# A change to a kernel

A Trainium2 kernel in raw Bass. Each change is traced through the code before it is run; then its result is given, and at the end why.

## The inputs

From the reference program:

~~~python
D_MODEL = 1024
BATCH = 1
SEQ = 256
DEPTH = 2
N_META = 16
CHUNK = 128
D_MIX = D_MODEL
RET_HEADS = 4
RET_DK = 128
RET_DV = 128
RET_WIDTH = RET_HEADS * RET_DV
RET_THETA = 10000.0
DIFF_HEADS = 4
DIFF_D = 64
DIFF_DV = 2 * DIFF_D
DIFF_WIDTH = DIFF_HEADS * DIFF_DV
ROPE_THETA = 500000.0
ROPE_DIMS = DIFF_D // 4
D_FF = 2816
EPS = 1e-6
IN_SIZES = (
    RET_HEADS * RET_DK,
    RET_HEADS * RET_DK,
    RET_WIDTH,
    RET_WIDTH,
    DIFF_HEADS * 2 * DIFF_D,
    DIFF_HEADS * 2 * DIFF_D,
    DIFF_WIDTH,
)
D_IN = sum(IN_SIZES)
DEPTH_2 = 1
GRID_W = 64
CTX_LEN = 256
HEAD_DIM = 64
A_WIDTH = D_MODEL // 4
A_HEADS = A_WIDTH // HEAD_DIM
A_CHUNK = 128
B_WIDTH = D_MODEL // 2
B_HEADS = B_WIDTH // HEAD_DIM
B_KV_HEADS = 2
B_GROUP = B_HEADS // B_KV_HEADS
B_KV_WIDTH = B_KV_HEADS * HEAD_DIM
Q_BLOCK = 128
ROPE_AXIS_DIM = HEAD_DIM // 2
ROPE_BASE = 10000.0
C_WIDTH = D_MODEL // 4
C_HEADS = C_WIDTH // HEAD_DIM
C_CHUNK = 64
MIX_WIDTH = A_WIDTH + B_WIDTH + C_WIDTH
def setup_inputs(seed=0):
    out = dict(first_inputs(seed))
    for name, value in second_inputs(seed + 1).items():
        if name != "x":
            out[name + "_2"] = value
    return out
def setup_inputs(seed=0):
    import zlib
    import numpy as np
    out = dict(_drawn_inputs(seed))
    spreads = {}
    factors = {'ctx_2': 3.681,
     'norm1_w_2': 8.0,
     'b_s_2': 8.0,
     'q_norm_w_2': 8.0,
     'k_norm_w_2': 8.0,
     'hgrn_norm_w_2': 8.0,
     'norm2_w_2': 6.037,
     'b_grp_2': 7.973,
     'b_exp_2': 26.775}
    for name, (base, spread) in spreads.items():
        noise = np.random.default_rng([zlib.crc32(name.encode()), seed]).standard_normal(out[name].shape)
        drawn = base * np.exp(spread * noise) if base else spread * noise
        out[name] = __import__('jax').numpy.asarray(drawn.astype(out[name].dtype))
    for name, factor in factors.items():
        out[name] = (out[name] * factor).astype(out[name].dtype)
    return out
~~~

## The kernel

This version passes the check below. Parts that the changes do not touch are left out, as marked.

~~~python
import math
from contextlib import ExitStack
import numpy as np
import concourse.bass as bass
from concourse import mybir
P = 128
D = 1024
C = D // P
META, SEQ = 16, 256
T = META + SEQ
DEPTH = 2
FF = 2816
F = FF // P
HEADS = 4
# ... lines 15 to 17 left out
SLOT = 2048
NS = 11
GU_SLOTS, DOWN_SLOTS = F, F // 2
IN_SLOTS, OUT_SLOTS = 14, 8
MOD_SLOTS, MOD_MIX = 24, 11
MOD_COLS = SLOT // C
LAYER_SLOTS = 2 * (GU_SLOTS + DOWN_SLOTS) + IN_SLOTS + MOD_MIX + OUT_SLOTS
FFN_SLOTS = GU_SLOTS + DOWN_SLOTS
MIX_SLOTS = IN_SLOTS + MOD_MIX + OUT_SLOTS
HALF = SLOT // 2
PER_ROUND = 2 * NS
HALVES = 2 * FFN_SLOTS
ARENA = 20304
SPLITS = 4
ROUNDS = LAYER_SLOTS // NS
# ... lines 33 to 50 left out
    at = 0
# ... lines 52 to 68 left out
def constants():
# ... lines 70 to 72 left out
        at, n = CON[name]
# ... lines 74 to 101 left out
    parts = []
# ... lines 103 to 123 left out
def build(nc, stream_ffn, stream_in, stream_out, stream_mod, stream_in2, stream_out2, stream_expert,
# ... lines 125 to 127 left out
    with ExitStack() as ctx:
        def sb(name, shape, dt=fp32):
            return ctx.enter_context(nc.sbuf_tensor(name, shape, dt))
        def sem(name):
            return ctx.enter_context(nc.semaphore(name))
        ring = sb("ring", [P, 12 * SLOT])
        ring_at = nc.sbuf_base - 4 * 12 * SLOT
        arena = sb("arena", [P, ARENA])
        arena_at = nc.sbuf_base - 4 * ARENA
# ... lines 137 to 139 left out
        ps = ctx.enter_context(nc.psum_tensor("ps", [P, 8, 512], fp32))
        def cut(tensor, at, *shape):
            n = int(np.prod(shape))
            piece = tensor[:, at:at + n]
            if len(shape) == 1:
                return piece
            names = "abcd"[:len(shape)]
            sizes = dict(zip(names[1:], shape[1:]))
            return piece.rearrange(f"p ({' '.join(names)}) -> p {' '.join(names)}", **sizes)
        def layout(tensor, at, items):
            found = {}
            for name, *shape in items:
                found[name] = cut(tensor, at, *shape)
                at += int(np.prod(shape))
            assert at <= tensor.shape[1], (at, tensor.shape)
            return found
        def V(name, *shape):
            at, n = VEC[name]
            return cut(vec, at, *(shape or (n,)))
        def K(name, *shape):
            at, n = CON[name]
            return cut(con, at, *(shape or (n,)))
        def slot(s, *shape):
            return cut(ring, s * SLOT, *shape)
        def parts(name, byte, *shape):
            n = int(np.prod(shape))
            return cut(nc.alloc_sbuf_tensor_at(name, [P, n], f32r, offset=byte), 0, *shape)
        m = layout(arena, 0, [("h", C, T), ("xn", C, T), ("rest", 1)])
        h, xn = m["h"], m["xn"]
        rest = 2 * C * T
        m = layout(arena, rest, [("hid", F, T), ("gate", 4, T), ("sq", C, T), ("std", T), ("rstd", T)])
        hid, gate_act, sq, std, rstd = m["hid"], m["gate"], m["sq"], m["std"], m["rstd"]
        xn_hi = parts("xn_hi", arena_at + 4 * C * T, C, T)
        xn_lo = parts("xn_lo", arena_at + 4 * (rest + F * T + 4 * T), C, T)
        hid0 = parts("hid0", arena_at + 4 * (rest + F * T + 4 * T + C * T), 2, T)
        w_split = [parts(f"w_split{b}", ring_at + 4 * NS * SLOT if b == 0 else arena_at + 4 * (ARENA - b * SLOT), 2, C, P)
                   for b in range(SPLITS)]
        assert rest + F * T + 4 * T + C * T + 2 * T <= ARENA - (SPLITS - 1) * SLOT
        xn32 = cut(arena, rest + (F - C) * T, C, T)
        m = layout(arena, rest, [
            ("rot", 16, T), ("raw", 4, T), ("rgate", HEADS, T), ("dv", 3, 512), ("rv", 3, 512),
            ("s", 2, 2, T), ("e", 2, 2, T), ("a", 2, T), ("aT", 2, 3, T), ("o", T), ("osq", T),
            ("ostd", T), ("orstd", T), ("retstd", T)])
# ... lines 183 to 194 stand in the diff
                              ("max", 2, 2), ("negmax", 2, 2), ("sum", 2, 2), ("rsum", 2, 2), ("nr", 2)])
        lam_dot, neglam, sub_w = m["lam_dot"], m["neglam"], m["sub"]
        s_max, neg_max, e_sum, e_rsum, neg_r = m["max"], m["negmax"], m["sum"], m["rsum"], m["nr"]
        consts_loaded, tables_loaded, h_loaded, out_stored = sem("consts_loaded"), sem("tables_loaded"), sem("h_loaded"), sem("out_stored")
        slot_full = [sem(f"slot_full{s}") for s in range(NS)]
        slot_done = sem("slot_done")
# ... lines 201 to 206 stand in the diff
        gate_act_ready, gate_up_used = sem("gate_act_ready"), sem("gate_up_used")
        y_ready = sem("y_ready")
        proj_evac, swap_ready, rot_ready, v_evac = (sem(x) for x in ("proj_evac", "swap_ready", "rot_ready", "v_evac"))
        scores_ready, max_ready, exp_ready, attn_ready, attn_turned, attnT_ready = (
            sem(x) for x in ("scores_ready", "max_ready", "exp_ready", "attn_ready", "attn_turned", "attnT_ready"))
        diff_o_ready, diff_sq_ready, diff_sum_ready, diff_std_ready = (
            sem(x) for x in ("diff_o_ready", "diff_sq_ready", "diff_sum_ready", "diff_std_ready"))
        ret_scores_ready, ret_decayed, ret_o_ready, ret_o_evac, ret_mean_ready, ret_centred, ret_sq_ready, ret_var_ready, ret_std_ready = (
            sem(x) for x in ("ret_scores_ready", "ret_decayed", "ret_o_ready", "ret_o_evac", "ret_mean_ready", "ret_centred",
                             "ret_sq_ready", "ret_var_ready", "ret_std_ready"))
        lam_dots_ready, lam_exp_ready = sem("lam_dots_ready"), sem("lam_exp_ready")
        diff_mixed, ret_mixed = sem("diff_mixed"), sem("ret_mixed")
        b0 = 2 * C * T
        m = layout(arena, b0, [("raw2", C, KEYS), ("x2n", C, KEYS), ("z", 4, KEYS), ("k", 4, KEYS), ("t1", 4, KEYS),
# ... lines 221 to 224 left out
        m = layout(arena, 0, [("B", 4, SEQ), ("G", 4, SEQ), ("zv", 4, SEQ), ("kraw", 2, KEYS), ("state", 4, 64)])
        decay_b, decay_g, zv, ak, state = m["B"], m["G"], m["zv"], m["kraw"], m["state"]
        m = layout(ring, NS * SLOT, [("qraw", 4, SEQ), ("vtok", 4, P), ("va", 2, SEQ)])
        aq, av, mlp_v = m["qraw"], m["vtok"], m["va"]
        sq2 = x2n[:, 0:4]
        m = layout(arena, 0, [("std2", KEYS), ("rstd2", KEYS)])
        std2, rstd2 = m["std2"], m["rstd2"]
        scaled2 = cut(arena, at_z, C, KEYS)
        y2 = cut(arena, at_z, C, SEQ)
# ... lines 234 to 257 left out
        R = m
# ... lines 259 to 261 left out
        MOD_AT = 64
# ... lines 263 to 268 left out
        big_full = [sem(f"big_full{b}") for b in range(BIG_SLOTS)]
        mod_row_ready, mod_turned, mod_ready = sem("mod_row_ready"), sem("mod_turned"), sem("mod_ready")
        ctx_loaded, router_loaded, spatial_loaded = sem("ctx_loaded"), sem("router_loaded"), sem("spatial_loaded")
        cc_ready, x_ready, sq2_ready, sq2_used, std2_ready, x2_scaled, x2n_ready = (
            sem(x) for x in ("cc_ready", "x_ready", "sq2_ready", "sq2_used", "std2_ready", "x2_scaled", "x2n_ready"))
        proj2_evac, gates_ready, scans_ready, decays_ready, kd_ready, kd_turned, kdT_ready, states_summed, state_ready, qx_ready = (
            sem(x) for x in ("proj2_evac", "gates_ready", "scans_ready", "decays_ready", "kd_ready", "kd_turned", "kdT_ready",
                             "states_summed", "state_ready", "qx_ready"))
        diff_ready, level_exp_ready, level_ready, gram_ready, gram_used = (
            sem(x) for x in ("diff_ready", "level_exp_ready", "level_ready", "gram_ready", "gram_used"))
        o2_ready, o2_sq_ready, o2_sum_ready, o2_std_ready = (sem(x) for x in ("o2_ready", "o2_sq_ready", "o2_sum_ready", "o2_std_ready"))
        v_ss_ready, v_std_ready, v_normed, mlp_mixed = (sem(x) for x in ("v_ss_ready", "v_std_ready", "v_normed", "mlp_mixed"))
        qk_sq_ready, qk_sum_ready, qk_std_ready, qk_normed, qk_swapped, qk_ready = (
            sem(x) for x in ("qk_sq_ready", "qk_sum_ready", "qk_std_ready", "qk_normed", "qk_swapped", "qk_ready"))
        s2_ready, s2_max_ready, s2_exp_ready, p2_ready, p2_turned, p2T_ready, pv2_ready = (
            sem(x) for x in ("s2_ready", "s2_max_ready", "s2_exp_ready", "p2_ready", "p2_turned", "p2T_ready", "pv2_ready"))
        y2_ready, x2_ready, sq3_ready, sum3_ready, std3_ready, h2_scaled, h2_ready = (
            sem(x) for x in ("y2_ready", "x2_ready", "sq3_ready", "sum3_ready", "std3_ready", "h2_scaled", "h2_ready"))
        logits_ready, gmax_ready, gexp_ready, top_ready, top_exp_ready, chosen_ready, ranks_ready, most_ready = (
            sem(x) for x in ("logits_ready", "gmax_ready", "gexp_ready", "top_ready", "top_exp_ready", "chosen_ready", "ranks_ready", "most_ready"))
        h2_turned, h2t_ready, sel_ready, sel_gate_ready, gathered, xs_ready, e_act_ready, e_hid_ready = (
            sem(x) for x in ("h2_turned", "h2t_ready", "sel_ready", "sel_gate_ready", "gathered", "xs_ready", "e_act_ready", "e_hid_ready"))
        hid_turned, hidT_ready, sel_turned, selT_ready, down_ready, ye_ready, big_done, experts_done, out_ready = (
            sem(x) for x in ("hid_turned", "hidT_ready", "sel_turned", "selT_ready", "down_ready", "ye_ready", "big_done", "experts_done", "out_ready"))
        TAIL = DEPTH * MIX_SLOTS
        N_LEVELS = len(LEVELS) + 2
        UNITS = [(j, hh, i) for j in range(4) for i in range(2) for hh in range(2)]
        ident, ones, half_ones = K("ident"), K("ones"), K("half_ones")
        eps, one = K("eps"), K("one")
        def split_of(i):
# ... lines 299 to 304 stand in the diff
            return cut(ring, j * SLOT + k * HALF, C, P)
        def hid_split(f):
            return (hid0[:, 0], hid0[:, 1]) if f == 0 else (xn_hi[:, (f + 2) % C], xn_lo[:, (f + 2) % C])
        block = ctx.enter_context(nc.Block())
        @block.sync
        def _(sp):
# ... lines 311 to 313 left out
            def fill(s, src):
                sp.dma_start(slot(s, SLOT)[:, :src.shape[-1]], src).then_inc(slot_full[s], 16)
            def split_away(n):
                sp.wait_ge(split_ready, 2 * n + 2)
            with sp.Fori(0, DEPTH) as l:
                used = l * MIX_SLOTS
                for i in range(2):
                    first = (2 * l + i) * FFN_SLOTS
                    for s in range(NS):
                        if i == 0:
                            split_away(first + s)
                        else:
                            sp.wait_ge(slot_done, used + MIX_SLOTS - NS + s + 1)
                        fill(s, stream_ffn[2 * l + i, s, :, :])
                    with sp.Fori(1, FFN_SLOTS // NS) as r:
# ... lines 329 to 333 left out
                    for q in range(MIX_SLOTS):
                        if q < NS:
                            split_away(first + FFN_SLOTS + q)
                        else:
                            sp.wait_ge(slot_done, used + q - NS + 1)
# ... lines 339 to 344 left out
            def tail_fill(q, src):
                if q < NS:
                    split_away(2 * DEPTH * FFN_SLOTS + q)
                else:
                    sp.wait_ge(slot_done, TAIL + q - NS + 1)
# ... lines 350 to 362 left out
            sp.wait_ge(slot_done, TAIL + TAIL_SLOTS)
            def experts(pass_):
                with sp.Fori(0, PAIRS) as pair:
                    for b in range(BIG_SLOTS):
                        sp.wait_ge(big_done, (pass_ * PAIRS + pair) * BIG_SLOTS + b + 1)
                        sp.dma_start(cut(ring, b * BIG, BIG), stream_expert[pair, b, :, :]).then_inc(big_full[b], 16)
# ... lines 369 to 378 left out
        def _(pe):
# ... lines 380 to 382 left out
            def slot_loaded(s, round_):
                pe.wait_ge(slot_full[s], round_ * 16 + 16)
# ... lines 385 to 393 left out
            def ffn(f, n):
                norm_sum(n, sq)
                with pe.Fori(0, GU_SLOTS // NS) as it:
                    for j in range(NS):
                        pe.wait_ge(gate_up_used, f * F + it * NS + j + 1)
                        for k in range(2):
                            i = 2 * j + k
                            pe.wait_ge(split_ready, f * HALVES + it * PER_ROUND + i + 1 + SPLIT_CREDITS)
                            w = w_split[split_of(i)[0]]
                            for c in range(C):
                                if i == 0:
                                    pe.wait_ge(xn_ready, f * C + c + 1)
                                last = product(ps[:, 2 * (j % 4) + k, 0:T], w, c, xn_hi[:, c], xn_lo[:, c], c == 0, c == C - 1)
                            last.then_inc(split_used, 1)
                at = f * HALVES + 2 * GU_SLOTS
                for i in range(F):
                    pe.wait_ge(split_ready, at + i + 1 + SPLIT_CREDITS)
                    pe.wait_ge(hid_split_ready, f * F + i + 1)
                    w = w_split[split_of(i)[0]]
                    hi, lo = hid_split(i)
                    if i == 0:
                        pe.wait_ge(gate_up_used, f * F + F + 2)
                    last_pair = 2 * ((NS - 1) % 4)
                    others = [o for o in range(C) if o not in (last_pair, last_pair + 1)]
                    for o in others + [last_pair, last_pair + 1] if i == 0 else range(C):
                        if i == 0 and o == last_pair:
                            pe.wait_ge(gate_up_used, f * F + F + 3)
                        last = product(ps[:, o, 0:T], w, o, hi, lo, i == 0, i == F - 1)
                        if i == F - 1 and o < C - 1:
                            last.then_inc(y_ready, 1)
                    last.then_inc(split_used, 1)
            def mod_rows(at, q, s, loaded):
                slot_loaded(s, loaded)
# ... lines 427 to 429 left out
                w = slot(s, C, MOD_COLS)
                for c in range(C):
                    last = pe.matmul(ps[32 * (c % 4):32 * (c % 4) + 32, 5, 0:MOD_COLS], cc[:, c], w[:, c], start=c < 4, stop=c >= C - 4)
                last.then_inc(slot_done, 1)
# ... lines 434 to 438 left out
            def mixer(l, n, round_):
                pe.wait_ge(tables_loaded, 16)
                norm_sum(n, msq)
                done = []
                def features(q, tile):
                    slot_loaded(q % NS, round_ + q // NS)
                    w = slot(q % NS, 2, C, P)
# ... lines 446 to 455 stand in the diff
                        pe.wait_ge(proj_evac, l * 20 + i + 1)
                        if i >= 2:
                            pe.wait_ge(rot_ready, l * 16 + i - 1)
                        pe.matmul(ps[:, 4 if i % 2 == 0 else 7, 0:T], K("diff_swap" if i < 8 else "ret_swap"), raw[:, i % 4],
                                  start=True, stop=True).then_inc(swap_ready, 1)
                def values(q, which):
# ... lines 462 to 464 left out
                    for half in range(2):
                        s = (q + half) % NS
                        slot_loaded(s, round_ + (q + half) // NS)
                        w = slot(s, 4, 512)
                        for c in range(4):
                            for t, (t0, nt) in enumerate(TT):
                                k = 4 * half + c
                                bank = (5, 6, 3)[t]
                                last = pe.matmul(ps[0:nt, bank, 0:512], xn[:, k, t0:t0 + nt], w[:, c], start=k == 0, stop=k == C - 1)
                        last.then_inc(slot_done, 1)
# ... lines 475 to 550 left out
                for u in range(12):
# ... lines 552 to 554 left out
                    if u < MOD_MIX:
                        q = IN_SLOTS + u
                        mod_rows(u, l * MOD_MIX + u, q % NS, round_ + q // NS)
# ... lines 558 to 564 left out
                    if u < MOD_MIX:
                        mod_turn(l * MOD_MIX + u)
                    (ret_scores, ret_out, ret_mean)[step](hd)
                ret_var(HEADS - 1)
# ... lines 569 to 582 stand in the diff
                mixer(l, 3 * l + 1, l * ROUNDS + FFN_SLOTS // NS)
                ffn(2 * l + 1, 3 * l + 2)
            norm_sum(3 * DEPTH, sq)
            pe.wait_ge(h_ready, 7 * C)
            def tail_slot(q, *shape):
                slot_loaded(q % NS, DEPTH * ROUNDS + q // NS)
                return slot(q % NS, *shape)
            for q in range(MOD_TAIL):
                mod_rows(1, DEPTH * MOD_MIX + q, q, DEPTH * ROUNDS)
                mod_turn(DEPTH * MOD_MIX + q)
# ... lines 593 to 602 left out
            def features(q, n, together):
# ... lines 604 to 612 left out
                last.then_inc(slot_done, 1)
            def tokens(q, n, tiles_):
# ... lines 615 to 621 left out
                last.then_inc(slot_done, 1)
# ... lines 623 to 742 left out
            for o in range(C):
# ... lines 744 to 746 left out
                last.then_inc(slot_done, 1)
# ... lines 748 to 785 left out
            def experts(pass_):
                gather(pass_ * (PAIRS + 1))
                with pe.Fori(0, PAIRS) as pair:
# ... lines 789 to 816 left out
                    for half in range(2):
# ... lines 818 to 821 left out
                        for f in range(FE // P):
                            for e in range(2):
                                rows = slice(CAP * e, CAP * e + CAP)
                                w = cut(ring, (4 + e) * BIG, FE // P, D)
# ... lines 826 to 839 left out
        def _(act):
            act.wait_ge(consts_loaded, 32)
            act.wait_ge(lam_dots_ready, 1)
            nc.scalar.activation(lam_dot, lam_dot, ACT.Exp).then_inc(lam_exp_ready, 1)
# ... lines 844 to 854 stand in the diff
            def weights_hi(f, round_, j, loaded):
                act.wait_ge(slot_full[j], loaded * 16 + 16)
                for k in range(2):
# ... lines 858 to 865 stand in the diff
                with act.Fori(0, GU_SLOTS // NS) as it:
                    for j in range(NS):
                        nxt = (j + 1) % NS
                        weights_hi(f, it + (j + 1) // NS, nxt, loaded + it + (j + 1) // NS)
                        act.wait_ge(split_used, f * HALVES + it * PER_ROUND + 2 * j + 1 + USED_CREDITS)
                        nc.scalar.activation(gate_act[:, j % 4], ps[:, 2 * (j % 4), 0:T], ACT.Silu).then_inc(gate_act_ready, 1)
                def hidden_hi(i):
                    act.wait_ge(gate_up_used, f * F + i + 1 + 3)
                    if i > 0:
                        act.wait_ge(split_used, f * HALVES + 2 * GU_SLOTS + max(0, i + 1 - C) + USED_CREDITS)
                    nc.scalar.activation(hid_split(i)[0], hid[:, i], ACT.Copy).then_inc(hid_hi_ready, 1)
                for j in range(DOWN_SLOTS):
                    for k in range(2):
                        hidden_hi(2 * j + k)
                    if j + 1 < DOWN_SLOTS:
                        weights_hi(f, 2, j + 1, loaded + 2)
# ... lines 882 to 890 stand in the diff
                            if i >= 4:
                                act.wait_ge(rot_ready, l * 16 + i - 3)
                            nc.scalar.activation(raw[:, i % 4], ps[:, i % 4, 0:T], ACT.Copy).then_inc(proj_evac, 1)
                        else:
                            nc.scalar.activation(rgate[:, i - 16], ps[:, i % 4, 0:T], ACT.Silu).then_inc(proj_evac, 1)
                def values(q, to):
                    act.wait_ge(slot_done, slots + q + 2)
                    for t, (_, nt) in enumerate(TT):
# ... lines 899 to 904 stand in the diff
                values(10, rv)
                for q in range(12, 14):
                    features(q, 2 * q - 8)
                def turned(u):
                    hd, t = divmod(u, 3)
                    t0, nt = TT[t]
                    act.wait_ge(attn_turned, l * 12 + u + 1)
                    if t == 0 and hd >= 2:
                        act.wait_ge(diff_o_ready, l * 4 + hd - 1)
                    full = min(t + 1, 2)
                    copy = nc.scalar.activation(aT_buf[:, hd % 2, 0:full, t0:t0 + nt],
                                                ps[:, 4, 0:full * P].rearrange("p (b i) -> p b i", b=full)[:, :, 0:nt], ACT.Copy)
                    if t == 2:
                        copy = nc.scalar.activation(aT_buf[0:META, hd % 2, 2, t0:t0 + nt], ps[0:META, 4, 2 * P:2 * P + nt], ACT.Copy)
                    copy.then_inc(attnT_ready, 1)
                def diff_evac(hd):
                    act.wait_ge(diff_o_ready, l * 4 + hd + 1)
                    if hd >= 1:
                        act.wait_ge(diff_mixed, l * 4 + hd)
                    nc.scalar.activation(o_buf, ps[:, 6, 0:T], ACT.Copy)
# ... lines 925 to 935 left out
                def ret_evac(hd):
                    act.wait_ge(ret_o_ready, l * 4 + hd + 1)
                    if hd >= 1:
                        act.wait_ge(ret_mixed, l * 4 + hd)
                    nc.scalar.activation(ret_o, ps[:, 7, 0:T], ACT.Copy).then_inc(ret_o_evac, 1)
# ... lines 941 to 947 left out
                for u in range(12):
# ... lines 949 to 951 left out
                    if u < MOD_MIX:
                        mod_evac(slots + IN_SLOTS + u + 1)
                    if u >= 1:
                        turned(u - 1)
                    if hd >= 1 and step == 0:
                        ret_deviation(hd - 1)
                    if step == 2:
                        ret_evac(hd)
                    if u + 1 < 12:
# ... lines 961 to 974 stand in the diff
            act.wait_ge(ctx_loaded, 16)
            for c in range(C):
                act.wait_ge(x_ready, c + 1)
# ... lines 978 to 989 left out
            def evac(q, *copies):
                nonlocal job
                act.wait_ge(slot_done, TAIL + MOD_TAIL + q + 1)
                for to, n, func in copies:
                    nc.scalar.activation(to, ps[:, job % 8, 0:n], func).then_inc(proj2_evac, 1)
# ... lines 995 to 997 left out
            evac(0, (ak[:, 0], KEYS, ACT.Copy), (ak[:, 1], KEYS, ACT.Copy))
            evac(1, (flat(aq[:, 0:2]), 512, ACT.Copy))
            evac(2, (flat(aq[:, 2:4]), 512, ACT.Copy))
# ... lines 1001 to 1013 left out
            nc.scalar.activation(mlp_mix.rearrange("p a b c -> p (a b c)"), ps[:, job % 8, 0:512], ACT.Copy).then_inc(proj2_evac, 1)
            job += 1
            evac(6, (z[:, 2], KEYS, ACT.Copy), (z[:, 3], KEYS, ACT.Copy))
            for i, to in enumerate((a_sin[:, 0:2], a_sin[:, 2:4], k_swapped)):
                act.wait_ge(qk_swapped, i + 1)
                nc.scalar.activation(flat(to), ps[:, job % 8, 0:512], ACT.Copy).then_inc(proj2_evac, 1)
# ... lines 1020 to 1040 left out
            nc.scalar.activation(flat(state), ps[:, 2, 0:SEQ], ACT.Copy).then_inc(state_ready, 1)
# ... lines 1042 to 1061 left out
            for n in range(len(UNITS)):
# ... lines 1063 to 1070 left out
                nc.scalar.activation(aeT[:, n % 2], ps[:, 4 + n % 2, 0:512], ACT.Copy).then_inc(p2T_ready, 1)
# ... lines 1072 to 1087 left out
            nc.scalar.activation(h2t.rearrange("p t d -> p (t d)"), ps[:, 4:8, :].rearrange("p b n -> p (b n)"), ACT.Copy).then_inc(h2t_ready, 1)
            def gathered_tokens(n):
                for half in range(2):
                    act.wait_ge(gathered, 2 * n + half + 1)
                    nc.scalar.activation(xs[:, 4 * half:4 * half + 4], ps[:, 6 + half, 0:512].rearrange("p (c s) -> p c s", s=P), ACT.Copy).then_inc(xs_ready, 1)
            def experts(pass_):
                gathered_tokens(pass_ * (PAIRS + 1))
                with act.Fori(0, PAIRS) as pair:
# ... lines 1096 to 1100 left out
                    nc.scalar.activation(hidT, ps[:, 4, 0:FE].rearrange("p (f s) -> p f s", s=P), ACT.Copy).then_inc(hidT_ready, 1)
                    act.wait_ge(sel_turned, n + 1)
                    nc.scalar.activation(selT, ps[:, 5, 0:SEQ], ACT.Copy).then_inc(selT_ready, 1)
                    act.wait_ge(down_ready, n + 1)
                    nc.scalar.activation(ye[:, 0:512], ps[:, 6, 0:512], ACT.Copy).then_inc(ye_ready, 1)
                    act.wait_ge(big_done, n * BIG_SLOTS + 2 * BIG_SLOTS)
                    nc.scalar.activation(ye[:, 512:D], ps[:, 7, 0:512], ACT.Copy).then_inc(ye_ready, 1)
# ... lines 1108 to 1113 left out
        def _(dve):
# ... lines 1115 to 1133 left out
            def norm(n, std_from, rstd_to):
                dve.wait_ge(std_ready, n + 1)
                nc.vector.reciprocal(rstd_to, std_from)
                dve.drain()
            def normed(n, c, to, by):
                return nc.vector.scalar_tensor_tensor(to[:, c], h[:, c], V("norms")[:, bass.ds(n * C + c, 1)], by, ALU.mult, ALU.mult)
            def residual(ready, scale):
                for o in range(C):
                    ready(o)
                    nc.vector.scalar_tensor_tensor(h[:, o], ps[:, o, 0:T], scale, h[:, o], ALU.mult, ALU.add).then_inc(h_ready, 1)
            def weights_lo(f, round_, j):
                for k in range(2):
                    b, _ = split_of(2 * j + k)
                    dve.wait_ge(hi_ready, f * HALVES + round_ * PER_ROUND + 2 * j + k + 1)
                    nc.vector.tensor_tensor(w_split[b][:, 1], half_of(j, k), w_split[b][:, 0].bitcast(fp32), ALU.subtract).then_inc(split_ready, 1)
            def ffn(f, n):
                weights_lo(f, 0, 0)
                norm(n, std, rstd)
                for c in range(C):
                    if c == 0:
                        normed(n, 0, xn32, rstd).then_inc(xn32_ready, 1)
                    if c + 1 < C:
                        normed(n, c + 1, xn32, rstd).then_inc(xn32_ready, 1)
                    dve.wait_ge(xn_hi_ready, f * C + c + 1)
                    nc.vector.tensor_tensor(xn_lo[:, c], xn32[:, c], xn_hi[:, c].bitcast(fp32), ALU.subtract).then_inc(xn_ready, 1)
                with dve.Fori(0, GU_SLOTS // NS) as it:
                    for j in range(NS):
                        weights_lo(f, it + (j + 1) // NS, (j + 1) % NS)
                        dve.wait_ge(gate_act_ready, f * F + it * NS + j + 1)
                        dve.wait_ge(split_used, f * HALVES + it * PER_ROUND + 2 * j + 2 + USED_CREDITS)
                        to = cut(arena, rest, F * T)[:, bass.ds(it * (NS * T) + j * T, T)]
                        nc.vector.tensor_tensor(to, gate_act[:, j % 4], ps[:, 2 * (j % 4) + 1, 0:T], ALU.mult).then_inc(gate_up_used, 1)
                def hidden_lo(i):
                    dve.wait_ge(hid_hi_ready, f * F + i + 1)
                    hi, lo = hid_split(i)
                    nc.vector.tensor_tensor(lo, hid[:, i], hi.bitcast(fp32), ALU.subtract).then_inc(hid_split_ready, 1)
                dve.drain()
                for j in range(DOWN_SLOTS):
                    for k in range(2):
                        hidden_lo(2 * j + k)
                    if j + 1 < DOWN_SLOTS:
                        weights_lo(f, 2, j + 1)
                def ready(o):
                    if o < C - 1:
                        dve.wait_ge(y_ready, f * (C - 1) + o + 1)
                    else:
                        dve.wait_ge(split_used, f * HALVES + HALVES + USED_CREDITS)
                residual(ready, 0.5)
            def mod_bias(q):
                dve.wait_ge(mod_turned, q + 1)
                to = small[:, bass.ds(MOD_AT + 4 * q, 4)].rearrange("p (o n) -> p o n", n=2)
                bias = V("b_mod")[:, bass.ds(2 * q, 2)].unsqueeze(2).to_broadcast([P, 2, 2])
# ... lines 1186 to 1195 stand in the diff
                    dve.wait_ge(swap_ready, l * 16 + i + 1)
                    nc.vector.tensor_tensor(t_sin[:, i % 2], ps[:, 4 if i % 2 == 0 else 7, 0:T], K(table + "_sin"), ALU.mult)
                    dve.drain()
# ... lines 1199 to 1220 left out
                def diff_norm(hd):
# ... lines 1222 to 1224 left out
                    nc.vector.scalar_tensor_tensor(y[:, 4 + hd], o_buf, sub_w[:, bass.ds(l, 1)], orstd, ALU.mult, ALU.mult).then_inc(diff_mixed, 1)
# ... lines 1226 to 1234 left out
                def ret_norm(hd):
# ... lines 1236 to 1238 left out
                    nc.vector.scalar_tensor_tensor(ret_o, ret_o, V("gn")[:, bass.ds(l * HEADS + hd, 1)], ret_std, ALU.mult, ALU.mult)
                    dve.drain()
                    nc.vector.tensor_tensor(y[:, hd], ret_o, rgate[:, hd], ALU.mult).then_inc(ret_mixed, 1)
                greatest(0)
                for u in range(12):
# ... lines 1244 to 1246 left out
                    if u >= 1:
                        mod_bias(l * MOD_MIX + u - 1)
# ... lines 1249 to 1251 left out
                    if u + 1 < 12:
                        greatest(u + 1)
                    if hd >= 1 and step == 0:
# ... lines 1255 to 1265 stand in the diff
                ffn(2 * l + 1, 3 * l + 2)
            def wide(a, n, m):
                return a.unsqueeze(2).to_broadcast([P, n, m])
# ... lines 1269 to 1271 left out
            nc.vector.reciprocal(rstd, std)
            dve.drain()
            for c in range(C):
                nc.vector.scalar_tensor_tensor(raw2[:, c, 0:SEQ], h[:, c, META:T], V("final")[:, c:c + 1], rstd[:, META:T], ALU.mult, ALU.mult).then_inc(x_ready, 1)
            for q in range(MOD_TAIL):
                mod_bias(DEPTH * MOD_MIX + q)
# ... lines 1278 to 1334 left out
            dve.wait_ge(slot_done, TAIL + MOD_TAIL + IN2_SLOTS)
            nc.vector.memset(S_acc, 0.0)
            def difference(n):
# ... lines 1338 to 1340 left out
                for d in range(2):
                    b = flat(decay_b[:, 2 * d:2 * d + 2]).rearrange("p (b m) -> p b m", m=2 * half)
                    to = flat(lev[:, n % 2, 2 * d:2 * d + 2]).rearrange("p (b m) -> p b m", m=2 * half)
# ... lines 1344 to 1346 left out
            def level(n):
                dve.wait_ge(level_exp_ready, n + 1)
                half = LEVELS[n] if n < len(LEVELS) else P
                for d in range(2):
                    to = lev[:, n % 2, 2 * d:2 * d + 2].rearrange("p i (b s m) -> p i b s m", s=2, m=half)
# ... lines 1352 to 1416 left out
            for o in range(C):
                dve.wait_ge(slot_done, TAIL + MOD_TAIL + IN2_SLOTS + o + 1)
# ... lines 1419 to 1454 left out
            nc.vector.tensor_tensor(R["d"], R["v2"], R["v1"], ALU.subtract).then_inc(top_ready, 1)
# ... lines 1456 to 1524 left out
def lay_out(x, meta_tokens, ffn1_norm, ffn1_w_gate, ffn1_w_up, ffn1_w_down, mix_norm, w_in, ret_gn_w, diff_subln_w,
# ... lines 1526 to 1530 left out
    ffn = np.empty((2 * DEPTH, GU_SLOTS + DOWN_SLOTS, P, SLOT), f)
    for l in range(DEPTH):
        for i, (g, u, d) in enumerate(((ffn1_w_gate, ffn1_w_up, ffn1_w_down), (ffn2_w_gate, ffn2_w_up, ffn2_w_down))):
            to = ffn[2 * l + i]
# ... lines 1535 to 1572 left out
        at, n = VEC[name]
# ... lines 1574 to 1608 left out
~~~

## The check

Each version is built for the chip and then run in the instruction-level simulator with its race detector on. The run must end, and the outputs must be finite and agree with the reference within bounds. A version can fail by a data race, a semaphore race, a deadlock, NaN or inf, wrong values, a read of memory that it has not written, or a refusal by the build. The simulator fills memory that was never written with NaN and refuses most reads of bytes that still belong to an earlier tile.

## Change 1, to the kernel above

~~~diff
--- before.py
+++ after.py
@@ -183,12 +183,21 @@
         rot, raw, rgate, dv, rv = m["rot"], m["raw"], m["rgate"], m["dv"], m["rv"]
         s_buf, e_buf, a_buf, aT_buf = m["s"], m["e"], m["a"], m["aT"]
         o_buf, osq, ostd, orstd, ret_std = m["o"], m["osq"], m["ostd"], m["orstd"], m["retstd"]
+        at = arena_at + 4 * (rest + 28 * T + 6 * 512)
+        mix_hi, mix_lo = parts("mix_hi", at, C, T), parts("mix_lo", at + 4 * C * T, C, T)
+        assert rest + 28 * T + 6 * 512 + 2 * C * T <= ARENA and 4 * T >= HALF
+        tile_split = [(w_split[0][:, 0], w_split[0][:, 1]),
+                      (parts("tile_hi", arena_at + 4 * (rest + 20 * T), C, P), parts("tile_lo", arena_at + 4 * (rest + 24 * T + 3 * 512), C, P))]
+        y_hi, y_lo = parts("y_hi", arena_at + 4 * rest, C, T), parts("y_lo", arena_at + 4 * (rest + C * T), C, T)
+        out_split = [tile_split[0], (parts("out_hi", arena_at + 4 * (rest + 24 * T + 6 * 512), C, P),
+                                     parts("out_lo", arena_at + 4 * (rest + 28 * T + 6 * 512), C, P))]
+        LATE = [HEADS - 1, 2 * HEADS - 1]
+        EARLY = [c for c in range(C) if c not in LATE]
         m = layout(arena, rest + 16 * T, [("sT", DEC), ("o", T), ("osq", T)])
         sT, ret_o, ret_sq = m["sT"], m["o"], m["osq"]
         t_cos, t_sin = s_buf[:, 0], s_buf[:, 1]
-        msq = cut(arena, rest + 16 * T + 8 * T, C, T)
-        mstd = cut(arena, rest + 16 * T + 8 * T + C * T, T)
-        mrstd = cut(arena, rest + 16 * T + 8 * T + C * T + T, T)
+        m = layout(arena, rest + 28 * T + 6 * 512, [("sq", C, T), ("lo", C, T), ("std", T), ("rstd", T)])
+        msq, mstd, mrstd = m["sq"], m["std"], m["rstd"]
         y = xn
         lam_prod = cut(arena, rest, DEPTH, 4, 64)
         m = layout(small, 0, [("lam", DEPTH * 4), ("lam_dot", DEPTH * 2), ("neglam", DEPTH), ("sub", DEPTH),
@@ -201,6 +210,10 @@
         hi_ready, split_ready, split_used = sem("hi_ready"), sem("split_ready"), sem("split_used")
         hid_hi_ready, hid_split_ready = sem("hid_hi_ready"), sem("hid_split_ready")
         xn32_ready, xn_hi_ready = sem("xn32_ready"), sem("xn_hi_ready")
+        y_hi_ready, y_split_ready, out_hi_ready, out_split_ready = (
+            sem(x) for x in ("y_hi_ready", "y_split_ready", "out_hi_ready", "out_split_ready"))
+        mix_hi_ready, mix_split_ready, tile_hi_ready, tile_ready, tile_used = (
+            sem(x) for x in ("mix_hi_ready", "mix_split_ready", "tile_hi_ready", "tile_ready", "tile_used"))
         h_ready = sem("h_ready")
         sq_ready, sumsq_ready, std_ready, xn_ready, mix_in_ready = (
             sem(x) for x in ("sq_ready", "sumsq_ready", "std_ready", "xn_ready", "mix_in_ready"))
@@ -299,6 +312,7 @@
             if i >= PER_ROUND - PER_ROUND % SPLITS or i >= SPLITS:
                 return i % SPLITS, SPLITS
             return i, (PER_ROUND % SPLITS if i < PER_ROUND % SPLITS else SPLITS + PER_ROUND % SPLITS)
+        ROTATED = 2 * HEADS + 2 * HEADS
         USED_CREDITS = SPLITS + PER_ROUND % SPLITS
         SPLIT_CREDITS = PER_ROUND
         def half_of(j, k):
@@ -446,10 +460,21 @@
                     if tile >= 4:
                         pe.wait_ge(proj_evac, l * 20 + tile - 2)
                     for i in range(2):
+                        if tile < ROTATED:
+                            pe.wait_ge(tile_ready, l * ROTATED + tile + i + 1)
                         for c in range(C):
+                            to = ps[:, (tile + i) % 4, 0:T]
+                            if tile >= ROTATED:
+                                last = pe.matmul(to, w[:, i, c], xn[:, c], start=c == 0, stop=c == C - 1)
+                                continue
                             if tile + i == 0:
-                                pe.wait_ge(mix_in_ready, l * C + c + 1)
-                            last = pe.matmul(ps[:, (tile + i) % 4, 0:T], w[:, i, c], xn[:, c], start=c == 0, stop=c == C - 1)
+                                pe.wait_ge(mix_split_ready, l * C + c + 1)
+                            hi, lo = tile_split[i]
+                            pe.matmul(to, hi[:, c], mix_hi[:, c], start=c == 0, stop=False)
+                            pe.matmul(to, hi[:, c], mix_lo[:, c], start=False, stop=False)
+                            last = pe.matmul(to, lo[:, c], mix_hi[:, c], start=False, stop=c == C - 1)
+                        if i == 0 and tile < ROTATED:
+                            last.then_inc(tile_used, 1)
                     last.then_inc(slot_done, 1)
                 def swaps(tile):
                     for i in range(tile, tile + 2):
@@ -569,14 +594,16 @@
                 turn(11)
                 diff_out(HEADS - 1)
                 diff_sum(HEADS - 1)
-                pe.wait_ge(ret_mixed, l * 4 + 4)
-                pe.wait_ge(diff_mixed, l * 4 + 4)
                 for o in range(C):
-                    q = IN_SLOTS + MOD_MIX + o
-                    slot_loaded(q % NS, round_ + q // NS)
-                    w = slot(q % NS, C, P)
-                    for c in range(C):
-                        last = pe.matmul(ps[:, o, 0:T], w[:, c], y[:, c], start=c == 0, stop=c == C - 1)
+                    pe.wait_ge(out_split_ready, l * C + o + 1)
+                    hi, lo = out_split[o % 2]
+                    for n_, c in enumerate(EARLY + LATE):
+                        if o == 0:
+                            pe.wait_ge(y_split_ready, l * C + n_ + 1)
+                        to = ps[:, o, 0:T]
+                        pe.matmul(to, hi[:, c], y_hi[:, c], start=n_ == 0, stop=False)
+                        pe.matmul(to, hi[:, c], y_lo[:, c], start=False, stop=False)
+                        last = pe.matmul(to, lo[:, c], y_hi[:, c], start=False, stop=n_ == C - 1)
                     last.then_inc(slot_done, 1)
             with pe.Fori(0, DEPTH) as l:
                 ffn(2 * l, 3 * l)
@@ -844,11 +871,11 @@
             nc.scalar.activation(cc[:, :, 0:2], V("c", C, 2), ACT.Silu).then_inc(cc_ready, 1)
             act.wait_ge(slot_full[0], 16)
             act.dma_start(con[:, FIRST_CON:], tables[:, FIRST_CON:]).then_inc(tables_loaded, 16)
-            def norm(n, squares, std_to, meanwhile=None):
+            def norm(n, squares, std_to, meanwhile=None, when=0):
                 for c in range(C):
                     act.wait_ge(h_ready, n * C + c + 1)
                     nc.scalar.activation(squares[:, c], h[:, c], ACT.Square).then_inc(sq_ready, 1)
-                    if c == 0 and meanwhile:
+                    if c == when and meanwhile:
                         meanwhile()
                 act.wait_ge(sumsq_ready, n + 1)
                 nc.scalar.activation(std_to, ps[:, 0, 0:T], ACT.Sqrt, bias=eps, scale=1.0 / D).then_inc(std_ready, 1)
@@ -858,8 +885,8 @@
                     b, ago = split_of(2 * j + k)
                     act.wait_ge(split_used, f * HALVES + round_ * PER_ROUND + 2 * j + k + 1 - ago + USED_CREDITS)
                     nc.scalar.activation(w_split[b][:, 0], half_of(j, k), ACT.Copy).then_inc(hi_ready, 1)
-            def ffn(f, n, loaded):
-                norm(n, sq, std, lambda: weights_hi(f, 0, 0, loaded))
+            def ffn(f, n, loaded, when):
+                norm(n, sq, std, lambda: weights_hi(f, 0, 0, loaded), when)
                 for c in range(C):
                     act.wait_ge(xn32_ready, f * C + c + 1)
                     nc.scalar.activation(xn_hi[:, c], xn32[:, c], ACT.Copy).then_inc(xn_hi_ready, 1)
@@ -882,9 +909,23 @@
             def mod_evac(slots):
                 act.wait_ge(slot_done, slots)
                 nc.scalar.activation(mod_row, ps[:, 5, 0:MOD_COLS], ACT.Copy).then_inc(mod_row_ready, 1)
-            def mixer(l, n, slots):
-                norm(n, msq, mstd)
+            def mixer(l, n, slots, rounds):
+                def tiles_hi(q):
+                    tile = 2 * q if q < 4 else 2 * q - 4
+                    act.wait_ge(slot_full[q % NS], (rounds + q // NS) * 16 + 16)
+                    for i in range(2):
+                        if tile > 0 and i == 0:
+                            act.wait_ge(tile_used, l * (ROTATED // 2) + tile // 2)
+                        if tile > 0 and i == 1:
+                            act.wait_ge(slot_done, slots + (q if q != 6 else 4))
+                        nc.scalar.activation(tile_split[i][0], half_of(q % NS, i), ACT.Copy).then_inc(tile_hi_ready, 1)
+                norm(n, msq, mstd, lambda: tiles_hi(0))
+                for c in range(C):
+                    act.wait_ge(mix_in_ready, l * C + c + 1)
+                    nc.scalar.activation(mix_hi[:, c], xn[:, c], ACT.Copy).then_inc(mix_hi_ready, 1)
                 def features(q, tile):
+                    if q < 9 and q != 3:
+                        tiles_hi(q + 1)
                     act.wait_ge(slot_done, slots + q + 1)
                     for i in range(tile, tile + 2):
                         if i < 16:
@@ -899,6 +940,7 @@
                         nc.scalar.activation(to[0:nt, t], ps[0:nt, (5, 6, 3)[t], 0:512], ACT.Copy).then_inc(v_evac, 1)
                 for q in range(4):
                     features(q, 2 * q)
+                tiles_hi(6)
                 values(4, dv)
                 for q in range(6, 10):
                     features(q, 2 * q - 4)
@@ -961,14 +1003,32 @@
                         exponentials(u + 1)
                     if hd >= 1 and step == 0:
                         diff_evac(hd - 1)
+                def out_hi(o):
+                    q = IN_SLOTS + MOD_MIX + o
+                    act.wait_ge(slot_full[q % NS], (rounds + q // NS) * 16 + 16)
+                    if o >= 2:
+                        act.wait_ge(slot_done, slots + q - 1)
+                    nc.scalar.activation(out_split[o % 2][0], half_of(q % NS, 0), ACT.Copy).then_inc(out_hi_ready, 1)
+                def y_hi_part(c):
+                    act.wait_ge(*((ret_mixed, l * 4 + c + 1) if c < HEADS else (diff_mixed, l * 4 + c - HEADS + 1)))
+                    nc.scalar.activation(y_hi[:, c], y[:, c], ACT.Copy).then_inc(y_hi_ready, 1)
                 ret_squares(HEADS - 1)
+                turned(11)
                 ret_deviation(HEADS - 1)
-                turned(11)
+                for c in EARLY[:HEADS - 1]:
+                    y_hi_part(c)
                 diff_evac(HEADS - 1)
+                for c in EARLY[HEADS - 1:]:
+                    y_hi_part(c)
+                out_hi(0)
+                for c in LATE:
+                    y_hi_part(c)
+                for o in range(1, C):
+                    out_hi(o)
             with act.Fori(0, DEPTH) as l:
-                ffn(2 * l, 3 * l, l * ROUNDS)
-                mixer(l, 3 * l + 1, l * MIX_SLOTS)
-                ffn(2 * l + 1, 3 * l + 2, l * ROUNDS + (FFN_SLOTS + MIX_SLOTS) // NS)
+                ffn(2 * l, 3 * l, l * ROUNDS, 0)
+                mixer(l, 3 * l + 1, l * MIX_SLOTS, l * ROUNDS + FFN_SLOTS // NS)
+                ffn(2 * l + 1, 3 * l + 2, l * ROUNDS + (FFN_SLOTS + MIX_SLOTS) // NS, C - 2)
             norm(3 * DEPTH, sq, std)
             for q in range(MOD_TAIL):
                 mod_evac(TAIL + q + 1)
@@ -1186,10 +1246,25 @@
                 nc.vector.tensor_tensor(to, ps[:, 5, MOD_COLS:MOD_COLS + 4].rearrange("p (o n) -> p o n", n=2), bias, ALU.add).then_inc(mod_ready, 1)
             def mixer(l, n, slots):
                 dve.wait_ge(tables_loaded, 16)
+                def tiles_lo(q):
+                    tile = 2 * q if q < 4 else 2 * q - 4
+                    for i in range(2):
+                        dve.wait_ge(tile_hi_ready, l * ROTATED + tile + i + 1)
+                        hi, lo = tile_split[i]
+                        nc.vector.tensor_tensor(lo, half_of(q % NS, i), hi.bitcast(fp32), ALU.subtract).then_inc(tile_ready, 1)
+                tiles_lo(0)
                 norm(n, mstd, mrstd)
                 for c in range(C):
-                    normed(n, c, xn, mrstd).then_inc(mix_in_ready, 1)
+                    if c == 0:
+                        normed(n, 0, xn, mrstd).then_inc(mix_in_ready, 1)
+                    if c + 1 < C:
+                        normed(n, c + 1, xn, mrstd).then_inc(mix_in_ready, 1)
+                    dve.wait_ge(mix_hi_ready, l * C + c + 1)
+                    nc.vector.tensor_tensor(mix_lo[:, c], xn[:, c], mix_hi[:, c].bitcast(fp32), ALU.subtract).then_inc(mix_split_ready, 1)
+                tiles_lo(1)
                 for i in range(16):
+                    if i % 2 == 0 and i // 2 + 2 < 8:
+                        tiles_lo((2, 3, 6, 7, 8, 9)[i // 2])
                     table = "diff" if i < 8 else "ret"
                     dve.wait_ge(proj_evac, l * 20 + i + 1)
                     nc.vector.tensor_tensor(t_cos[:, i % 2], raw[:, i % 4], K(table + "_cos"), ALU.mult)
@@ -1255,11 +1330,31 @@
                         ret_norm(hd - 1)
                     if hd >= 1 and step == 1:
                         diff_norm(hd - 1)
+                def out_lo(o):
+                    dve.wait_ge(out_hi_ready, l * C + o + 1)
+                    hi, lo = out_split[o % 2]
+                    nc.vector.tensor_tensor(lo, half_of((IN_SLOTS + MOD_MIX + o) % NS, 0), hi.bitcast(fp32), ALU.subtract).then_inc(out_split_ready, 1)
+                def y_lo_part(n_):
+                    c = (EARLY + LATE)[n_]
+                    dve.wait_ge(y_hi_ready, l * C + n_ + 1)
+                    nc.vector.tensor_tensor(y_lo[:, c], y[:, c], y_hi[:, c].bitcast(fp32), ALU.subtract).then_inc(y_split_ready, 1)
                 centred(HEADS - 1)
                 combine(11)
                 ret_norm(HEADS - 1)
+                for n_ in range(HEADS - 1):
+                    y_lo_part(n_)
                 diff_norm(HEADS - 1)
-                residual(lambda o: dve.wait_ge(slot_done, slots + IN_SLOTS + MOD_MIX + o + 1), 1.0)
+                for n_ in range(HEADS - 1, 2 * HEADS - 2):
+                    y_lo_part(n_)
+                out_lo(0)
+                for n_ in range(2 * HEADS - 2, C):
+                    y_lo_part(n_)
+                out_lo(1)
+                def ready(o):
+                    if 1 <= o < C - 1:
+                        out_lo(o + 1)
+                    dve.wait_ge(slot_done, slots + IN_SLOTS + MOD_MIX + o + 1)
+                residual(ready, 1.0)
             with dve.Fori(0, DEPTH) as l:
                 ffn(2 * l, 3 * l)
                 mixer(l, 3 * l + 1, l * MIX_SLOTS)
~~~

### Trace

1. The hunks in order.
- Layout: `mix_hi`/`mix_lo`, `tile_split`, `y_hi`/`y_lo`, `out_split`, `EARLY`/`LATE`; `msq`, `mstd`, `mrstd` move.
- Nine semaphores; `ROTATED` = 16.
- PE `features`: for tiles below 16, three products from split operands; new waits and `tile_used`.
- PE output projection: split operands; the `ret_mixed`, `diff_mixed` and `slot_loaded` waits go.
- ACT: `norm` gains `when`; `tiles_hi`, the `mix_hi` copies, `out_hi` and `y_hi_part` are added; `turned(11)` moves before `ret_deviation`.
- DVE: `tiles_lo`, `mix_lo`, `out_lo`, `y_lo_part`, and a new `ready`.

2. Addresses in fp32 columns, with T = 272 and rest = 4352. The mixer layout is rot 4352–8704, raw to 9792, rgate to 10880, dv to 12416, rv to 13952, s to 15040, e to 16128, a to 16672, aT to 18304, then five T-wide rows to 19664.
The new `msq`/`mix_hi` is 15040–17216, `mix_lo` 17216–19392, `mstd` to 19664, `mrstd` to 19936. ARENA is 20304, so both fit. `tile_hi` is 9792–10816 (in rgate), `tile_lo` 12416–13440 (in rv), `out_hi` 13952–14976 (in s), `out_lo` 15040–16064 (in e). `y_hi` and `y_lo` cover rot exactly.

3. Does early mixer work overwrite live FFN data? `w_split` 1, 2 and 3 start at 18256, 16208 and 14160. The last down half is i = 21, which `split_of` puts in buffer 1; i = 20 uses buffer 0. ACT runs `tiles_hi(0)` after the first `h_ready`, which follows `y_ready` from half 21, output 0. Matmuls complete in program order by the Trainium skill's TensorE page, so half 20 is over and buffer 0 is free. `msq` ends at 17216, in buffers 2 and 3 (halves 18, 19). `tile_hi` covers hid rows 20–21 and gate, which were consumed before half 21.
`tile_lo` touches `xn_lo[7]`, which half 21 reads. DVE writes it only after `residual`, whose last `ready` waits for the final `split_used`. `mstd` lies in buffer 1, but `sumsq_ready` needs all eight squares, hence all of `h`.

4. Tile recycling. At q = 0 nothing more is needed. At q = 1, i = 0 waits `tile_used` >= 1 and i = 1 waits `slot_done` >= slots + 1. At q = 6 (tile 8) these are 4 and slots + 4, which skips the value slots rightly. At q = 9 (tile 14) they are 7 and slots + 9. DVE writes `lo` after `tile_hi_ready`, so it inherits the release. PE waits for `l * ROTATED + tile + i + 1`, matching one `tile_ready` per half; layer 1 starts from 16 and from 8 for `tile_used`.
The ring slot itself is released by `slot_done` from PE, after both ACT and DVE have read it.

5. Can PE, ACT and DVE wait in a ring? DVE does slots 0 and 1, then at i = 0 `tiles_lo(2)`. That needs ACT in `features(1)`, needing PE's slot 1, whose tiles are already split. At i = 2, `tiles_lo(3)` needs PE's slot 2, split at i = 0. At i = 4, `tiles_lo(6)` needs ACT past the evacuation of tiles 6, 7, which wait for rot 3 and 4; DVE has done rotations 0–3, so four increments exist. At i = 6, `tiles_lo(7)` needs PE's slot 6, split at i = 4, and the value evacuations. At i = 10, `tiles_lo(9)` needs slot 8, split at i = 8, with ACT's tiles 10 and 11 asking for rot 7 and 8, and ten are available.
PE's calling order for `swaps` is left out. Swap 2k + 1 asks for rot 2k, which DVE has before entering i = 2k, so swaps one slot after the matching features cause no cycle.

6. Lifetimes in the projections. `mix_hi` reuses `msq`: ACT waits `mix_in_ready`, which follows `std_ready`, itself after `sumsq_ready`, so PE has finished reading the squares. `mix_lo[c]` reads `xn[c]` just written by DVE; the Trainium skill's Vector page warns that its drain alone does not make that safe. Here `dve.wait_ge(mix_hi_ready, l * C + c + 1)` follows ACT's wait on that write's completion. The e, a and aT regions return only in attention, after ACT has waited for the slots through 13. `values(10, rv)` waits slots + 12, and rgate waits slots + 13, both beyond the last split tile. Value tiles reading `xn` are covered by PE's earlier `mix_split_ready` waits.

7. Reordered ending: does `turned(11)` before `ret_deviation(3)` deadlock? `turned(11)` needs PE's turn, which needs `combine(11)`, which DVE issues before `ret_norm(3)`. No link needs the deviation. The in-loop order is also `turned`, `ret_deviation`, `diff_evac`. The bank of `ret_var` is in lines left out, so a bank conflict there cannot be decided.

8. `y_hi` over rot: ACT writes it after `attn_turned` for unit 11, issued by PE behind every diff score. `y_lo` covers the ret rows, and follows `centred(3)`, which stands after the last retention head's scores. ACT's order is c = 0, 1, 2, 4, 5, 6, 3, 7; DVE and PE use `EARLY + LATE`, the same. Counts 1–8 therefore name the same parts. DVE's `diff_norm(3)` needs only ACT's `diff_evac(3)`, preceded by parts 0–2 whose `ret_mixed` counts were raised in the loop.

9. What replaces the removed waits? PE first waits `out_split_ready` l*8 + 1; DVE issues `out_lo(0)` after `ret_norm(3)` and `diff_norm(3)`, both of which ACT has also waited for before `y_hi_part` of 3 and 7. The loss of `slot_loaded` is closed by ACT's `slot_full` wait in `out_hi`.

10. Output buffers: `out_hi(2)` has q = 27 and waits slots + 26, the completion of output 0. `out_hi(7)`, q = 32, waits slots + 31, output 5. DVE's `ready(1)` runs `out_lo(2)`, which needs only output 0, whose weights and all eight y parts are split already; `ready(6)` runs `out_lo(7)`. No ring of waits. s and e are dead after `combine(11)`.

11. The next FFN: squares at 11424–13600 miss every output operand. `when` = 6 lets `weights_hi` write buffers 0 and 1; `h_ready` for row 6 required output 6, the last reader of `w_split[0]`, and output 7 uses the other pair. Buffer 1 at 18256 is above `out_lo`. `std` and `rstd` wait for all rows. `slot_full[0]` needs slot_done 23, already reached.

12. Operands: `half_of` spans [128, 8, 128], equal to `w[:, i]` and to the output slot's first half. The f32r copy, bitcast subtraction and three products mirror the FFN forms `weights_hi`, `weights_lo` and `product`; `start` falls only on the first of each bank's chain. Dropping low×low should leave a small error.

13. Forecast: no fault follows from the printed lines. The riskiest access is ACT writing `w_split[0]` for the next FFN while the output projection runs; `act.wait_ge(h_ready, n * C + c + 1)` at c = 6 closes it. The residual risks are the unprinted PE interleaving and PSUM bank uses, and the numerical bound. A pass is expected.

Verdict before the run: it passes the check (chance of passing: 83 in 100).

### Result

The version passed the check.

## Why change 1 passed

A near version failed with a data race:

~~~text
RaceCondition: Single-core race (core 0)
WRITE(w_split0_52) without proper synchronization with prior op READ(w_split0_52) which is DVE instruction #360, but this WRITE is only synchronized with DVE instructions through #358.
Prior Instruction I-9694 : DVE TensorTensor wait:S[out_hi_ready]>=R[DVE_tmp_8953] out=[dt.float32r@w_split0_52_set+1024:[[2048, 128], [1, 1024]]] in=[dt.float32@ring_set+18432:[[24576, 128], [1, 1024]], dt.float32@w_split0_52_set:[[2048, 128], [1, 1024]]] op=AluOpType.subtract  update:S[out_split_ready]++1
[cut]
~~~

From that version to this one (the hunks that bear on the fault; one other is left out):

~~~diff
--- before.py
+++ after.py
@@ -871,9 +872,9 @@
             act.wait_ge(slot_full[0], 16)
             act.dma_start(con[:, FIRST_CON:], tables[:, FIRST_CON:]).then_inc(tables_loaded, 16)
-            def norm(n, squares, std_to, meanwhile=None):
+            def norm(n, squares, std_to, meanwhile=None, when=0):
                 for c in range(C):
                     act.wait_ge(h_ready, n * C + c + 1)
                     nc.scalar.activation(squares[:, c], h[:, c], ACT.Square).then_inc(sq_ready, 1)
-                    if c == 0 and meanwhile:
+                    if c == when and meanwhile:
                         meanwhile()
                 act.wait_ge(sumsq_ready, n + 1)
@@ -885,6 +886,6 @@
                     act.wait_ge(split_used, f * HALVES + round_ * PER_ROUND + 2 * j + k + 1 - ago + USED_CREDITS)
                     nc.scalar.activation(w_split[b][:, 0], half_of(j, k), ACT.Copy).then_inc(hi_ready, 1)
-            def ffn(f, n, loaded):
-                norm(n, sq, std, lambda: weights_hi(f, 0, 0, loaded))
+            def ffn(f, n, loaded, when):
+                norm(n, sq, std, lambda: weights_hi(f, 0, 0, loaded), when)
                 for c in range(C):
                     act.wait_ge(xn32_ready, f * C + c + 1)
@@ -1026,7 +1027,7 @@
                     out_hi(o)
             with act.Fori(0, DEPTH) as l:
-                ffn(2 * l, 3 * l, l * ROUNDS)
+                ffn(2 * l, 3 * l, l * ROUNDS, 0)
                 mixer(l, 3 * l + 1, l * MIX_SLOTS, l * ROUNDS + FFN_SLOTS // NS)
-                ffn(2 * l + 1, 3 * l + 2, l * ROUNDS + (FFN_SLOTS + MIX_SLOTS) // NS)
+                ffn(2 * l + 1, 3 * l + 2, l * ROUNDS + (FFN_SLOTS + MIX_SLOTS) // NS, C - 2)
             norm(3 * DEPTH, sq, std)
             for q in range(MOD_TAIL):
~~~

The easiest place to break is `w_split[0]`. It serves as `out_split[0]` for even outputs, and the next FFN's first `weights_hi` writes it again. That copy's `split_used` wait counts FFN products only, so it says nothing about the projection.

The closing line is `if c == when and meanwhile:` with `C - 2` passed for the second FFN. ACT then issues the copy after `act.wait_ge(h_ready, n * C + c + 1)` at c = 6. Row 6's residual waited for output 6, the last even output, and output 6 waited `out_split_ready` from `out_lo(6)`. So the PE reads and the DVE read of the buffer are both over.

The near version used `c == 0`. Its message names a DVE subtraction reading `w_split0_52_set` and ring offset 18432, which is 9 * 2048, slot 9. Since (25 + 6) % 11 = 9, this is `out_lo(6)`. ACT's strongest order there came from `out_hi(7)`, which waits for output 5 and hence `out_lo(5)`. DVE then issues residual 4 and `out_lo(6)`, which fits "#358" against #360. The writer is cut from the message; the first `weights_hi` copy is likely.

The deciding rule comes from the message: a write must be ordered after the earlier read on another engine. The wait chain comes from the code.

The trace in hindsight. The forecast was right. Step 11 decided it: row 6 of `h_ready` required output 6, "the last reader of `w_split[0]`", and step 13 named the same access as the riskiest and quoted the wait that closes it. Step 5 left the PE calling order of `swaps` open and step 7 the bank of `ret_var`, both in left-out lines; the pass settles these, and the numerical bound of step 12, for the simulator only. A chip was not run.

To carry over. When a buffer of one phase is borrowed by another, check that the first write after the borrowing waits for the borrower's last reader, on every engine that reads it; the older phase's own usage counter does not count those reads.
